# A change to a kernel

A Trainium2 kernel in raw Bass. Each change is traced through the code before it is run; then its result is given, and at the end why.

## The inputs

From the reference program:

~~~python
D_MODEL = 1024
BATCH = 1
SEQ = 1024
DEPTH = 1
DEC_BATCH = 8
DEC_SEQ = 1
PAST_LEN = 8192
PAGE_SIZE = 128
N_META = 16
MIX_WIDTH = D_MODEL
CONV_CH = MIX_WIDTH // 2
CONV_WIDTH = 3
RET_HEADS = 4
QK_DIM = (MIX_WIDTH // 2) // RET_HEADS
V_DIM = (MIX_WIDTH // 2) // RET_HEADS
RET_WIDTH = RET_HEADS * V_DIM
CHUNK = 128
D_FF = 4 * D_MODEL
ROPE_BASE = 10000.0
EPS = 1e-6
IN_WIDTHS = (CONV_CH, CONV_CH, CONV_CH, RET_HEADS * QK_DIM, RET_HEADS * QK_DIM, RET_WIDTH, RET_WIDTH)
IN_TOTAL = sum(IN_WIDTHS)
SPLITS = tuple(int(s) for s in np.cumsum(IN_WIDTHS)[:-1])
kernel_name = "hymba_conv_retention_decode_step"
_drawn_inputs = setup_inputs
def setup_inputs(seed: int = 0) -> dict:
    key = jax.random.key(seed)
    ks = jax.random.split(key, 16)
    f32 = jnp.float32
    return {
        "x_prompt": jax.random.normal(ks[0], (BATCH, SEQ, D_MODEL), f32),
        "x_sample": jax.random.normal(ks[1], (DEC_BATCH, DEC_SEQ, D_MODEL), f32),
        "cache_conv": jax.random.normal(ks[2], (DEPTH, DEC_BATCH, CONV_WIDTH - 1, CONV_CH), f32),
        "state_ret": 0.5 * jax.random.normal(ks[3], (DEPTH, DEC_BATCH, RET_HEADS, QK_DIM, V_DIM), f32),
        "meta_tokens": jax.random.normal(ks[4], (N_META, D_MODEL), f32),
        "norm_mix": 1.0 + 0.02 * jax.random.normal(ks[5], (DEPTH, D_MODEL), f32),
        "w_in": jax.random.normal(ks[6], (DEPTH, D_MODEL, IN_TOTAL), f32) * D_MODEL ** -0.5,
        "conv_w": jax.random.normal(ks[7], (DEPTH, CONV_WIDTH, CONV_CH), f32) * CONV_WIDTH ** -0.5,
        "w_out": jax.random.normal(ks[8], (DEPTH, MIX_WIDTH, D_MODEL), f32) * MIX_WIDTH ** -0.5,
        "norm_mlp": 1.0 + 0.02 * jax.random.normal(ks[9], (DEPTH, D_MODEL), f32),
        "w_up": jax.random.normal(ks[10], (DEPTH, D_MODEL, D_FF), f32) * D_MODEL ** -0.5,
        "w_down": jax.random.normal(ks[11], (DEPTH, D_FF, D_MODEL), f32) * D_FF ** -0.5,
        "norm_final": 1.0 + 0.02 * jax.random.normal(ks[12], (D_MODEL,), f32),
    }
def setup_inputs(seed=0):
    import zlib
    import numpy as np
    out = dict(_drawn_inputs(seed))
    spreads = {}
    factors = {'norm_mlp': 3.573, 'norm_final': 2.859}
    for name, (base, spread) in spreads.items():
        noise = np.random.default_rng([zlib.crc32(name.encode()), seed]).standard_normal(out[name].shape)
        drawn = base * np.exp(spread * noise) if base else spread * noise
        out[name] = __import__('jax').numpy.asarray(drawn.astype(out[name].dtype))
    for name, factor in factors.items():
        out[name] = (out[name] * factor).astype(out[name].dtype)
    return out
~~~

## The kernel

This version passes the check below. Parts that the changes do not touch are left out, as marked.

~~~python
from contextlib import ExitStack
import concourse.bass as bass
import numpy as np
from concourse import mybir
from concourse.alu_op_type import AluOpType as ALU
F32 = mybir.dt.float32
F32R = mybir.dt.float32r
ACT = mybir.ActivationFunctionType
P = 128
D = 1024
META = 16
SEQ = 1024
SAMPLES = 8
PAST = 8192
HEADS = 4
DFF = 4 * D
EPS = 1e-6
DK = 128
KT = D // P
PROMPT = META + SEQ
COLS = PROMPT + SAMPLES
# ... lines 22 to 27 stand in the diff
INUNITS = 6
CH = D // 2
SCALE = float(DK) ** -0.5
U0, C0, B0, Q0, K0, V0, G0 = (4 * i for i in range(7))
GMIX, GMLP, CW, CACHE = 0, KT, 2 * KT, 2 * KT + 12
PROWS = CACHE + SAMPLES * 2 * 4
GAM, GAMP, KDEC, KDECT = range(4)
G_IN = XT
G_HEAD = INUNITS * NT
G_OUT = G_IN + HEADS * G_HEAD
U_IN = KT
U_OUT = U_IN + HEADS * INUNITS
LOADS_OUT = [1 + 2 * HEADS] * 3 + [1]
HALF = (COLS - META) // 2
TQ = HALF // 2
# ... lines 43 to 46 left out
A_OP = ((0, 0), 1, (0, 1), 2, 0, (1, 1), 3)
BANK = (0, 1, 0, 1, 2, 1, 2)
# ... lines 49 to 65 left out
    c0 = META + HALF * half
# ... lines 67 to 97 left out
def program(nc, io):
    ctx = ExitStack()
    with ctx:
        place = [16512]
        def at(name, shape, dt, offset):
            return nc.alloc_sbuf_tensor_at(name, [P, *shape], dt, offset=offset)
        def region(size):
            here = place[0]
            place[0] = here + -(-size // 32) * 32
            assert place[0] <= 229344, place[0]
            return here
        def sem(name):
            return ctx.enter_context(nc.semaphore(name))
        W4 = 4 * COLS
# ... lines 112 to 122 left out
        k_rot = at("k_rot", [COLS], F32, o + XT * CH * 4)
# ... lines 124 to 129 left out
        OP = 4 * 4 * HALF
# ... lines 131 to 133 left out
        w2 = region(4 * 4096)
# ... lines 135 to 138 left out
        t = region(3 * W4 + XT * P * 4 + 2 * 4096)
        x_raw = at("x_raw", [3, D], F32, t)
        cu = at("cu", [COLS], F32, t)
        u_n = at("u_n", [COLS], F32, t + W4)
        o_tok = at("o_tok", [CHUNKS, P], F32, t + 2 * W4)
        q_dec = at("q_dec", [COLS], F32, t + 2 * W4 + XT * P * 4)
        state = at("state", [SAMPLES, P], F32, t + 3 * W4 + XT * P * 4)
        v_bc = at("v_bc", [SAMPLES, P], F32, t + 3 * W4 + XT * P * 4 + 4096)
        r1, r2 = region(8 * (START[0] + TW)), region(8 * (START[0] + TW))
        rot1 = at("rot1", [2, START[0] + TW], F32, r1)
# ... lines 149 to 158 stand in the diff
        hsc = at("hsc", [HEADS, 8], F32, region(128))
        ident_at = region(512)
        ident = at("ident", [P], F32, ident_at)
        ones = at("ones", [P], F32, region(512))
        prm = at("prm", [PROWS], F32, region(4 * PROWS))
        small = at("small", [104], F32, region(416))
        eps = small[:, 0:1]
        ssq_x, std_x, rstd_x = small[:, 1:10], small[:, 10:19], small[:, 19:28]
        ms_o, std_o, rstd_o = small[:, 28:38], small[:, 38:48], small[:, 48:58]
        k_smp = small[:, 58:66]
        ssq_f, std_f, rstd_f = small[:, 96:98], small[:, 100:102], small[:, 102:104]
        c_tail = at("c_tail", [HEADS, 2 + SAMPLES], F32, region(160))
        z0 = rstd_at
        O_END = o + 4 * OP
        S_LAST = z0 + 4 * OP
        S_NEXT = S_LAST + 4 * 2 * HALF
        assert S_NEXT + 4 * HALF <= ident_at
        OP_HI = (z0, a + 2 * OP, a, y, z0 + 2 * OP, y + 2 * OP, o)
        OP_LO = (z0 + OP, a + 3 * OP, a + OP, y + OP, z0 + 3 * OP, y + 3 * OP, o + OP)
# ... lines 178 to 181 left out
        r_all = at("r_all", [2, HALF], F32, S_LAST)
        b_one = at("b_one", [HALF], F32, S_NEXT)
        up_raw = [at(f"up_raw{s}", [2, KT, P], F32, w + 8192 * (1 - s)) for s in range(2)]
        o2 = o + 2 * OP
# ... lines 186 to 193 left out
        dn_raw = [at("dn_raw0", [4, 2, P], F32, w + OP), at("dn_raw1", [4, 2, P], F32, o2 + 12288)]
        dn_s = [at(f"dn_s{i}", [2, P], F32, w + OP + 4096 + 1024 * i if i < 3 else S_NEXT) for i in range(4)]
        assert OP + 4096 + 3072 <= 16384
        a1 = at("a1", [4, HALF], F32, o2)
        def mid_place(par, j, lo):
            at_q = 7 * par + j
            return (OP_LO if lo else OP_HI)[at_q // 2] + OP // 2 * (at_q % 2)
# ... lines 201 to 207 stand in the diff
                return SLOT[i // 2] + 2048 * (i % 2)
            if n == 1:
                return SECOND[i]
# ... lines 211 to 213 left out
        gain_f = at("gain_f", [D], F32, FREE[11])
        y_out = [at(f"y_out{s}", [D], F32, FREE[(12, 13, 9, 10)[s]]) for s in range(4)]
# ... lines 216 to 223 left out
            row, half = ACC[n][which]
            return hid[:, row, META + HALF * half:META + HALF * half + HALF]
        h_dram = nc.dram_tensor("h_dram", (P, KT, COLS - META), F32, kind="Internal").ap()
# ... lines 227 to 232 stand in the diff
        MAIN = bank[0:3]
        O_B, SC_B, KT_B, S_B, SMP_B = bank[3:8]
# ... lines 235 to 242 stand in the diff
        xT_done, xhi_done, xlo_done = sem("xT_done"), sem("xhi_done"), sem("xlo_done")
        ssqx_done, stdx_done, rstdx_done = sem("ssqx_done"), sem("stdx_done"), sem("rstdx_done")
        rx_moved, pack_ready = sem("rx_moved"), sem("pack_ready")
        rope_ready = sem("rope_ready")
        w_gained, w_high, w_ready = sem("w_gained"), sem("w_high"), sem("w_ready")
        main_done, main_read = sem("main_done"), sem("main_read")
# ... lines 249 to 254 stand in the diff
        smp_done, smp_read = sem("smp_done"), sem("smp_read")
        silu_done, vtail_ready = sem("silu_done"), sem("vtail_ready")
# ... lines 257 to 263 stand in the diff
        up_in, up_sums, up_high, up_ready = [sem("up_in0"), sem("up_in1")], sem("up_sums"), sem("up_high"), sem("up_ready")
        up_done, s1_done, x_copied, up_read = sem("up_done"), sem("s1_done"), sem("x_copied"), sem("up_read")
        up_scaled, mid_set, mid_sums = sem("up_scaled"), sem("mid_set"), sem("mid_sums")
        first_saved, rest_saved = [sem(f"first_saved{i}") for i in range(2)], [sem(f"rest_saved{i}") for i in range(2)]
        c22_saved, c21_saved = [sem(f"c22_saved{i}") for i in range(2)], [sem(f"c21_saved{i}") for i in range(2)]
        dn_in, dn_sums, dn_high, dn_ready = [sem("dn_in0"), sem("dn_in1")], sem("dn_sums"), sem("dn_high"), sem("dn_ready")
        dn_done, dn_read, a1_copied = sem("dn_done"), sem("dn_read"), sem("a1_copied")
        mid_in, mid_high, mid_ready = [sem(f"mid_in{j}") for j in range(7)], sem("mid_high"), sem("mid_ready")
        h_back, closed, gathered = [sem(f"h_back{i}") for i in range(4)], sem("closed"), sem("gathered")
        fT_done, fsq_done, fstd_done, frstd_done, f_ready = (sem(n) for n in (
            "fT_done", "fsq_done", "fstd_done", "frstd_done", "f_ready"))
        dve_own, passed = sem("dve_own"), sem("passed")
        def stores(passes, parity):
            return 16 * ((passes + 1 - parity) // 2)
        def wait_alone(engine, semaphore, value):
            engine.wait_ge(semaphore, value)
            engine.sem_inc(passed, 1)
        w_in_t = io["w_in"][0].rearrange("(k p) n -> p k n", p=P)
# ... lines 282 to 285 left out
        IN_TILES = [K0, Q0, U0, C0, G0, B0]
# ... lines 287 to 298 left out
        def unit(slot, ktiles):
            return w_raw[:, slot, :].rearrange("p (k n) -> p k n", k=ktiles)
        block = ctx.enter_context(nc.Block())
        @block.sync
        def _(sp):
            def load_x(i):
# ... lines 305 to 308 left out
                if i == 0:
                    sp.dma_start(x_raw[:, s, 0:CH], xp[0:P, 0:CH]).then_inc(x_half, 16)
                    sp.dma_start(ident[:, :], io["ident"]).then_inc(ident_in, 16)
                    sp.dma_start(unit(0, 2)[:, 0:1, :], w_in_t[:, 0:1, V0 * P:(V0 + 4) * P]).then_inc(wv_first, 16)
                    sp.dma_start(x_raw[:, s, CH:D], xp[0:P, CH:D]).then_inc(x_in[s], 16)
                    sp.dma_start(unit(0, 2)[:, 1:2, :], w_in_t[:, 1:2, V0 * P:(V0 + 4) * P]).then_inc(raw_in[0], 16)
# ... lines 315 to 320 left out
            def load_v(u):
                sp.dma_start(unit(u, 2), w_in_t[:, 2 * u:2 * u + 2, V0 * P:(V0 + 4) * P]).then_inc(raw_in[u], 16)
# ... lines 323 to 325 left out
            sp.dma_start(prm_raw[GMLP:GMLP + KT, :], io["norm_mlp"].rearrange("l (k p) -> (l k) p", p=P)).then_inc(prm_in, 16)
            sp.dma_start(prm_raw[CW:CW + 12, :], io["conv_w"].rearrange("l r (c p) -> (l r c) p", p=P)).then_inc(prm_in, 16)
            sp.dma_start(prm_raw[CACHE:PROWS, :], io["cache_conv"].rearrange("l b r (c p) -> (l b r c) p", p=P)).then_inc(prm_in, 16)
# ... lines 329 to 332 left out
            sp.dma_start(cosr[:, :], io["cos_t"]).then_inc(tab_in, 16)
            sp.dma_start(sinr[:, :], io["sin_t"]).then_inc(tab_in, 16)
            sp.dma_start(mask[:, :, :], io["mask_t"]).then_inc(tab_in, 16)
# ... lines 336 to 351 stand in the diff
            def load_up(u):
                for i in range(2):
                    c0 = P * (u + UNITS * i)
                    sp.dma_start(up_raw[u % 2][:, i, :, :], w_up_t[:, :, c0:c0 + P]).then_inc(up_in[u % 2], 16)
            def save_h(n):
                sp.wait_ge(h_done, 3 * n + 3)
                sp.dma_start(h_dram[:, n, :], hid[:, n, META:COLS]).then_inc(h_saved[n], 16)
# ... lines 359 to 370 left out
            for t in range(2):
                sp.wait_ge(std2_done, t + 1)
                sp.dma_start(s_dram.rearrange("(l t c) -> t l c", l=2, t=2)[t:t + 1, :, :], std_row[t][0:1, :, :]).then_inc(r_moved, 16)
            sp.wait_ge(r_moved, 32)
            sp.dma_start(std_col[0:86, :], s_dram.rearrange("(p c) -> p c", c=12)).then_inc(r_moved, 16)
# ... lines 376 to 382 stand in the diff
                sp.dma_start(m_dram[q, :, j, :], hid_half(j, 0)).then_inc((first_saved, c22_saved, c21_saved)[which][q % 2], 16)
            def store_sums(q):
                sp.wait_ge(mid_sums, 4 * q + 4)
# ... lines 386 to 449 left out
            for wi in range(NW):
# ... lines 451 to 458 left out
                        load_h(n + 1, i)
                if b > 1:
                    load_mids(wi)
# ... lines 462 to 468 stand in the diff
                if l is None:
                    for half in range(2):
                        r0 = HALF * half + c0
                        sp.dma_start(io["y_prompt"][0, r0:r0 + n, :], y[n * half:n * half + n, :]).then_inc(y_stored[i % 4], 16)
                elif l and c1 == HALF:
                    sp.dma_start(io["y_prompt"][0, HALF + c0:SEQ, :], y[0:n - SAMPLES, :]).then_inc(y_stored[i % 4], 16)
                    sp.dma_start(io["y_sample"].rearrange("b s d -> (b s) d"), y[n - SAMPLES:n, :]).then_inc(y_stored[i % 4], 16)
                elif i == len(FINAL) - 1:
                    r0 = HALF * l + c0
                    sp.dma_start(io["y_prompt"][0, r0:r0 + n, 0:CH], y[0:n, 0:CH]).then_inc(y_stored[i % 4], 16)
                else:
                    r0 = HALF * l + c0
                    sp.dma_start(io["y_prompt"][0, r0:r0 + n, :], y[0:n, :]).then_inc(y_stored[i % 4], 16)
# ... lines 482 to 484 left out
            sp.wait_ge(state_out, 16 * HEADS + 16)
            sp.wait_ge(S_out, 16 * HEADS + 16)
        @block.gpsimd
        def _(pool):
            g = nc.gpsimd
            def gain(slot, loaded, gtile, ktiles=KT, k0=0):
                pool.wait_ge(raw_in[slot], loaded)
# ... lines 492 to 497 left out
            pool.wait_ge(tab_in, 80)
# ... lines 499 to 587 left out
            def down_low(wi, i):
                n = dn_slot(wi)
                src = dn_raw[wi % 2][:, 2 * A_OP[i][0] + A_OP[i][1], :, :] if i in (0, 2, 5) else dn_s[A_OP[i]][:, :, :]
                pool.wait_ge(dn_high, 7 * wi + i + 1)
                g.tensor_tensor(dn_lo[n][i][:, :, :], src, dn_hi[n][i][:, :, :], ALU.subtract).then_inc(dn_ready, 1)
# ... lines 593 to 614 left out
        def _(act):
            s = nc.scalar
            def high(slot, dst_slot, used, dst=w_hi):
# ... lines 618 to 624 stand in the diff
                c0, c1 = tok(i)
                for hf in halves:
                    act.wait_ge(xT_done, 2 * i + hf + 1)
                    src = XT_B[i % 2][hf][:, :].rearrange("p (k c) -> p k c", c=P)[:, :, 0:rows_of(i)]
                    if i == XT - 1:
                        s.activation(x_end[:, 4 * hf:4 * hf + 4, 0:LAST], src, ACT.Copy)
                        s.activation(x_end[:, 4 * hf:4 * hf + 4, LAST:32], src[:, :, 0:32 - LAST], ACT.Copy)
                        for c0, c1, r0 in ENDS:
                            ins = s.activation(x_hi[:, 4 * hf:4 * hf + 4, c0:c1], src[:, :, r0:r0 + c1 - c0], ACT.Copy)
# ... lines 634 to 636 left out
            for i in range(XT):
                rows = rows_of(i)
                if i > 1:
                    x_high(i)
                if i == 0:
                    x_high(0, (0,))
                    act.wait_ge(prm_t, 1)
                    s.activation(prm[:, 0:KT], SMP_B[:, 0:KT], ACT.Copy).then_inc(prm_ready, 1)
                    act.wait_ge(prm_ready, 1)
                    for k in range(KT):
                        if k == 2:
                            x_high(0, (1,))
                        act.wait_ge(raw_in[k // 2] if k else wv_first, 16)
                        s.activation(wv_hi[:, k, :], unit(k // 2, 2)[:, k % 2, :], ACT.Copy, scale=prm[:, GMIX + k:GMIX + k + 1]).then_inc(w_high, 1)
                    act.wait_ge(prm_t, 2)
                    s.activation(prm[:, KT:PROWS], SMP_B[:, KT:PROWS], ACT.Copy).then_inc(prm_ready, 1)
# ... lines 653 to 656 left out
                s.activation(q_dec[0:rows, 0:D], x_raw[0:rows, i % 3, :], ACT.Square, accum_out=ssq_x[0:rows, i:i + 1]).then_inc(ssqx_done, 1)
# ... lines 658 to 660 left out
                s.activation(std_x[0:rows, i:i + 1], ssq_x[0:rows, i:i + 1], ACT.Sqrt, scale=1.0 / D, bias=eps[0:rows, :]).then_inc(stdx_done, 1)
            act.wait_ge(rstdx_done, XT)
            act.wait_ge(prm_t, 3)
            s.activation(r_rows[0:XT, :], SMP_B[0:XT, 0:P], ACT.Copy).then_inc(prm_ready, 1)
            act.wait_ge(prm_ready, 3)
            act.dma_start(rx_dram[META:PROMPT].rearrange("(c p) -> c p", p=P), r_rows[0:CHUNKS, :]).then_inc(rx_moved, 16)
            for c0, c1, r0 in ENDS:
                act.dma_start(rx_dram[c0:c1].unsqueeze(0), r_rows[CHUNKS:XT, r0:r0 + c1 - c0]).then_inc(rx_moved, 16)
# ... lines 669 to 671 left out
            act.dma_start(rstd_b[:, :], rx_dram[0:COLS].unsqueeze(0).to_broadcast([P, COLS])).then_inc(rx_moved, 16)
            act.wait_ge(main_read, G_IN)
            act.dma_start(io["v_smp"], v[META:LAST, XT - 1, :]).then_inc(vs_out, 16)
            def retention(h, step):
                if step > 0:
                    c = step - 1
                    act.wait_ge(o_done, CHUNKS * h + c + 1)
# ... lines 679 to 689 stand in the diff
                    ins = s.activation(y_hi[:, k0:k1, l, :], y_raw[:, k0:k1, c0:c1], ACT.Copy)
                ins.then_inc(yhi_done, 1)
            def head(h, last):
                for n in range(INUNITS):
                    if n + 1 < INUNITS or not last:
                        act.wait_ge(w_gained, INUNITS * h + n + 2)
                    else:
                        act.wait_ge(raw_in[0], 16 * (LOADS_OUT[0] + 1))
                    high((n + 1) % 3 if n + 1 < INUNITS else 0, (n + 1) % 2, G_HEAD * h + (G_IN + NT * n))
                    for t in range(NT):
                        j = NT * n + t
                        if chunk_step(2 * j) is not None:
                            retention(h, chunk_step(2 * j))
                        if j == 4:
                            act.wait_ge(rot_added, 6 * h + 3)
# ... lines 705 to 711 stand in the diff
                            retention(h, chunk_step(2 * j + 1))
                        if j == 11:
                            act.wait_ge(state_new, h + 1)
                            act.dma_start(io["new_ret_sample"][0, :, bass.ds(h, 1), :, :].rearrange("b h d e -> d (b h) e"), state[:, :, :]).then_inc(state_out, 16)
                        if j == 12:
                            act.wait_ge(smp_done, 2 * h + 1)
                            s.activation(o_smp[:, :], SMP_B[:, 0:SAMPLES], ACT.Copy)
                            s.activation(sq_smp[:, :], SMP_B[:, 0:SAMPLES], ACT.Square).then_inc(smp_read, 1)
                            s.activation(std_o[:, 0:CHUNKS], ms_o[:, 0:CHUNKS], ACT.Sqrt, scale=1.0 / DK, bias=eps).then_inc(std_ready, 1)
                            act.wait_ge(S_ready, 9 * h + 9)
                            act.dma_start(io["new_ret_prompt"][0, 0, bass.ds(h, 1), :, :].rearrange("h d e -> (h d) e"), S[:, :]).then_inc(S_out, 16)
                        if j == 13:
                            act.wait_ge(smp_done, 2 * h + 2)
                            s.activation(std_smp[:, :], SMP_B[:, SAMPLES:2 * SAMPLES], ACT.Sqrt, scale=1.0 / DK, bias=eps).then_inc(smp_read, 1)
# ... lines 726 to 730 left out
                if last:
                    most, rest = ((0, HEADS - 1), (HEADS, KT)), ((HEADS - 1, HEADS),)
                    act.wait_ge(y_ready, 2 * h + 4)
# ... lines 734 to 743 left out
            s.activation(c_rows[0:2 + SAMPLES, :], SMP_B[0:2 + SAMPLES, :], ACT.Copy).then_inc(crows_ready, 1)
# ... lines 745 to 759 left out
            def op_split(i, k):
# ... lines 761 to 767 left out
                src = hid_half(n, 1 if i in (1, 4, 6) else 0)
# ... lines 769 to 814 left out
            def down_split(wi, i):
# ... lines 816 to 826 left out
                if i in (0, 2, 5):
                    act.wait_ge(dn_in[wi % 2], 64 * (wi // 2 + 1))
                    src = dn_raw[wi % 2][:, 2 * A_OP[i][0] + A_OP[i][1], :, :]
                else:
                    act.wait_ge(dn_sums, 4 * wi + A_OP[i] + 1)
                    src = dn_s[A_OP[i]][:, :, :]
# ... lines 833 to 903 left out
            for i in range(len(FINAL)):
                rows, count = final_rows(i), final_count(i)
# ... lines 906 to 924 left out
        def _(dve):
# ... lines 926 to 933 left out
            def read_v(i):
                rows = rows_of(i)
                dve.wait_ge(rstdx_done, i + 1)
                dve.wait_ge(main_done, i + 1)
                src = MAIN[i % 3][0:rows, :]
                if i == XT - 1:
# ... lines 940 to 943 left out
                    src = vt[0:rows, :]
                d.tensor_scalar(v[0:rows, i, :], src, rstd_x[0:rows, i:i + 1], None, ALU.mult).then_inc(main_read, 1)
            def row_rms(i):
                rows = rows_of(i)
# ... lines 948 to 950 left out
            def x_low(i, halves=(0, 1)):
                c0, c1 = tok(i)
                for hf in halves:
                    dve.wait_ge(xhi_done, 2 * i + hf + 1)
                    src = XT_B[i % 2][hf][:, :].rearrange("p (k c) -> p k c", c=P)[:, :, 0:rows_of(i)]
# ... lines 956 to 962 left out
            for i in range(XT):
                if i > 1:
                    x_low(i)
                if i == 0:
                    x_low(0, (0,))
                    for k in range(KT):
# ... lines 969 to 971 left out
                        d.scalar_tensor_tensor(out=wv_lo[:, k, :], in0=unit(k // 2, 2)[:, k % 2, :], scalar=prm[:, GMIX + k:GMIX + k + 1],
                                               in1=wv_hi[:, k, :], op0=ALU.mult, op1=ALU.subtract).then_inc(w_ready, 1)
# ... lines 974 to 984 left out
            def retention(h, step):
                if step == 0:
                    dve.wait_ge(Sinc_done, 9 * h + 1)
                    dve.wait_ge(S_out, 16 * h + 16)
                    d.tensor_copy(S[:, :], S_B[:, 0:P]).then_inc(S_ready, 1)
                elif step > 0:
                    dve.wait_ge(Sinc_done, 9 * h + step + 1)
                    dve.wait_ge(S_ready, 9 * h + step)
# ... lines 993 to 999 stand in the diff
                dve.wait_ge(yhi_done, count)
                for k0, k1 in parts:
                    d.tensor_tensor(y_lo[:, k0:k1, c0:c1], y_raw[:, k0:k1, c0:c1], y_hi[:, k0:k1, l, :], ALU.subtract).then_inc(ylo_done, 1)
            def head(h, last):
# ... lines 1004 to 1009 left out
                for n in range(INUNITS):
                    for t in range(NT):
# ... lines 1012 to 1019 left out
                        if j == 13:
                            dve.wait_ge(std_ready, h + 1)
                            mine(d.reciprocal(rstd_o[:, 0:CHUNKS], std_o[:, 0:CHUNKS]))
                            d.tensor_tensor(o_tok[:, :, :], o_tok[:, :, :], rstd_o[:, 0:CHUNKS].unsqueeze(2).to_broadcast([P, CHUNKS, P]), ALU.mult).then_inc(o_normed, 1)
                        if j == 15:
# ... lines 1025 to 1030 left out
                            for i, yb in enumerate((SC_B, KT_B)):
                                dve.wait_ge(yT_done, 2 * h + i + 1)
                                yr = y_raw[:, bass.ds(4 + h, 1), META + CH * i:META + CH * i + CH]
                                d.tensor_tensor(yr, yb.unsqueeze(1), yr, ALU.mult).then_inc(y_ready, 1)
# ... lines 1035 to 1038 left out
                        if n < 2:
                            sl = j % 2
                            if j >= 2:
                                dve.wait_ge(rot_added, 6 * h + (j - 1))
# ... lines 1043 to 1048 stand in the diff
                            dve.wait_ge(u_ready, 3 * h + t + 1)
                            d.tensor_tensor(cu[:, a0:a1], pb[:, 0:w], u_n[:, a0:a1], ALU.mult).then_inc(main_read, 1)
                        elif n == 4:
                            d.tensor_tensor(y_raw[:, bass.ds(4 + h, 1), a0:a1], pb[:, 0:TW].unsqueeze(1), rstd_b[:, a0:a1].unsqueeze(1), ALU.mult).then_inc(main_read, 1)
                        else:
                            if t == 0:
                                dve.wait_ge(gate_ready, h + 1)
                            yb = y_raw[:, bass.ds(h, 1), a0:a1]
                            d.tensor_tensor(yb, pb[:, 0:TW].unsqueeze(1), yb, ALU.mult).then_inc(main_read, 1)
                        if chunk_step(2 * j + 1) is not None:
                            retention(h, chunk_step(2 * j + 1))
# ... lines 1060 to 1066 stand in the diff
                            if j == 10:
                                last_b.then_inc(state_new, 1)
                        if j == 11:
                            def cw(r):
                                return prm[:, bass.ds(h + (CW + 4 * r), 1)]
                            def cache(r):
                                rows_ = prm[:, CACHE:PROWS].rearrange("p (b r c) -> p r c b", b=SAMPLES, r=2)
                                return rows_[:, r, bass.ds(h, 1), :]
# ... lines 1075 to 1083 left out
                            d.tensor_copy(c_tail[:, bass.ds(h, 1), :], cucols(PROMPT - 2, COLS)).then_inc(ctail_done, 1)
                            d.scalar_tensor_tensor(out=yp, in0=cucols(META, PROMPT), scalar=cw(2), in1=yp, op0=ALU.mult, op1=ALU.add)
                            d.scalar_tensor_tensor(out=ys, in0=cucols(PROMPT, COLS), scalar=cw(2), in1=ys, op0=ALU.mult, op1=ALU.add).then_inc(conv_done, 1)
# ... lines 1087 to 1129 left out
            def op_rest(i, k):
                n = k + 4 if i in (2, 6) else k
                dve.wait_ge(op_high[i], k + 1)
                src = hid_half(n, 1 if i in (1, 4, 6) else 0)
# ... lines 1134 to 1143 left out
            def up_low(u, i):
                dve.wait_ge(up_high, 7 * u + i + 1)
                if i in (0, 2, 5):
                    r, c = A_OP[i]
                    src = up_raw[u % 2][:, r, 4 * c:4 * c + 4, :]
                else:
                    src = (up_s if u else up_s0)[A_OP[i]][:, :].rearrange("p (k n) -> p k n", n=P)
# ... lines 1151 to 1188 left out
            r_cols = halves(r_all[:, :, :].rearrange("p l c -> p (l c)")[:, 0:HALF]), halves(r_all[:, :, :].rearrange("p l c -> p (l c)")[:, HALF:2 * HALF])
            def scaled(q, which):
                x = (b11, b22, b21, b12)[which]
                src = pair[0][:, :, 0:TQ] if q and which == 0 else x
                if which:
                    dve.wait_ge(up_read, 5 * q + which + 2)
# ... lines 1195 to 1201 stand in the diff
                c12 = hid_half(3, 1)
                if i == 0:
                    dve.wait_ge(mid_set, 4 * q + 4)
# ... lines 1205 to 1207 left out
                elif i == 1:
# ... lines 1209 to 1218 left out
            for q in range(UNITS):
                yb, zb = pair[1][:, :, 0:TQ], pair[2][:, :, 0:TQ]
                for i in range(7):
# ... lines 1222 to 1273 left out
                    if q == 0 and i == 3:
                        for k in range(4):
                            op_rest(6, k)
                        dve.wait_ge(r_moved, 48)
                        d.reciprocal(std_col[0:86, :], std_col[0:86, :]).then_inc(rstd2_done, 1)
# ... lines 1279 to 1288 left out
            def final_norm(i, part=None):
                rows, j = final_rows(i), i % 2
                if part in (None, 0, 2):
                    dve.wait_ge(fstd_done, i + 1)
# ... lines 1293 to 1299 stand in the diff
                    d.scalar_tensor_tensor(out=y_out[i % 4][0:rows, :].rearrange("p (h c) -> p h c", h=2), in0=final_bank(i)[0:rows, :, :],
                                           scalar=rstd_f[0:rows, j:j + 1], in1=gain_f[0:rows, :].rearrange("p (h c) -> p h c", h=2),
                                           op0=ALU.mult, op1=ALU.mult).then_inc(f_ready, 1)
                elif part < 2:
                    f0, f1 = CH * part, CH * part + CH
                    ins = d.scalar_tensor_tensor(out=y_out[i % 4][0:rows, f0:f1], in0=final_bank(i)[0:rows, part, :], scalar=rstd_f[0:rows, j:j + 1],
                                                 in1=gain_f[0:rows, f0:f1], op0=ALU.mult, op1=ALU.mult)
                    if part or i == len(FINAL) - 1:
                        ins.then_inc(f_ready, 1)
            def first_sums():
                dve.wait_ge(fsq_done, FIRST_LATE + 1)
                d.tensor_scalar(eps_p, ssq_p, 1.0 / D, EPS, ALU.mult, ALU.add).then_inc(frstd_done, 1)
            for q, (b, n, ts) in enumerate(DN):
# ... lines 1313 to 1315 left out
                for i in range(7):
                    src = half_bank(i)[:, 0:c1 - c0].unsqueeze(1) if len(ts) == 1 else pair[BANK[i]][:, :, 0:TQ]
# ... lines 1318 to 1366 left out
        def _(pe):
            m_ = nc.tensor
# ... lines 1369 to 1378 left out
            def transposes(i, ks=range(KT)):
                rows = rows_of(i)
# ... lines 1381 to 1392 left out
            def v_rows(i):
# ... lines 1394 to 1407 left out
                if i == 0:
                    for k in range(KT):
                        if k == 1:
                            transposes(0, range(4, KT))
                        if k == KT - 2:
                            pe.wait_ge(prm_in, 48)
                            m_.transpose(SMP_B[:, 0:PROWS], prm_raw[0:PROWS, :], ident[0:PROWS, 0:PROWS]).then_inc(prm_t, 1)
# ... lines 1415 to 1419 left out
                        if k:
                            pe.wait_ge(w_ready, k)
                            m_.matmul(out, x_hi[:, k - 1, c0:c1], wv_lo[:, k - 1, :], start=False, stop=False)
                    pe.wait_ge(w_ready, KT)
                else:
                    for k in range(KT):
                        m_.matmul(out, x_hi[:, k, c0:c1], wv_hi[:, k, :], start=k == 0, stop=False)
                        m_.matmul(out, x_lo[:, k, c0:c1], wv_hi[:, k, :], start=False, stop=False)
                        if k < KT - 1:
                            m_.matmul(out, x_hi[:, k, c0:c1], wv_lo[:, k, :], start=False, stop=False)
                m_.matmul(out, x_hi[:, KT - 1, c0:c1], wv_lo[:, KT - 1, :], start=False, stop=True).then_inc(main_done, 1)
            def keep_warm(n):
                for _ in range(n):
                    m_.matmul(MAIN[2][:, 0:P], ones[:, :], ones[:, :], start=True, stop=True)
            pe.wait_ge(const_set, 2)
# ... lines 1435 to 1441 stand in the diff
                v_rows(i)
                if i + 2 < XT:
                    transposes(i + 2)
                if i == XT - 2:
                    pe.wait_ge(rstdx_done, XT)
                    m_.transpose(SMP_B[0:XT, 0:P], rstd_x, ident[:, :]).then_inc(prm_t, 1)
            def w_pairs(slot, src_hi, src_lo, a0, a1, order=range(KT), width=P, n0=0, hi=w_hi, lo=w_lo):
                return [(hi[:, slot, width * k + n0:width * k + n0 + P], lo[:, slot, width * k + n0:width * k + n0 + P],
# ... lines 1450 to 1458 stand in the diff
                    vc = v[:, c, bass.ds(h * P, P)]
                    pe.wait_ge(masked, CHUNKS * h + c + 1)
                    pe.wait_ge(S_ready, 9 * h + c + 1)
                    if c:
# ... lines 1463 to 1480 stand in the diff
                    for t in range(NT):
                        j = NT * n + t
                        a0, a1 = unit_cols(n, t)
# ... lines 1484 to 1491 left out
                        if j == 12:
                            pe.wait_ge(state_new, h + 1)
                            pe.wait_ge(rot_added, 6 * h + 6)
# ... lines 1495 to 1497 left out
                        if j == 13:
                            pe.wait_ge(smp_read, 2 * h + 1)
                            m_.matmul(SMP_B[:, SAMPLES:2 * SAMPLES], ones[:, :], sq_smp[:, :], start=True, stop=True).then_inc(smp_done, 1)
# ... lines 1501 to 1509 left out
            pe.wait_ge(ctail_done, HEADS)
            pe.wait_ge(smp_read, 2 * HEADS)
# ... lines 1512 to 1584 left out
            def final_transposes(i, fs=range(KT), early=False):
# ... lines 1586 to 1600 left out
                for f in fs:
                    src = rest_f[:, f, :] if l is None else acc(f % 4, 2 * (f // 4) + l)[:, c0:c1]
# ... lines 1603 to 1672 left out
def kernel(**inputs):
# ... lines 1674 to 1676 left out
    arrays, io = {}, {}
# ... lines 1678 to 1681 left out
    for name, a in arrays.items():
        io[name[:-5]] = nc.dram_tensor(name, a.shape, mybir.dt.from_np(a.dtype), kind="ExternalInput").ap()
    for name, shape in _OUTS.items():
        io[name] = nc.dram_tensor(name + "_dram", shape, F32, kind="ExternalOutput").ap()
    io["v_smp"] = nc.dram_tensor("v_smp_dram", (SAMPLES, CH), F32, kind="Internal").ap()
# ... lines 1687 to 1689 left out
~~~

## The check

Each version is built for the chip and then run in the instruction-level simulator with its race detector on. The run must end, and the outputs must be finite and agree with the reference within bounds. A version can fail by a data race, a semaphore race, a deadlock, NaN or inf, wrong values, a read of memory that it has not written, or a refusal by the build. The simulator fills memory that was never written with NaN and refuses most reads of bytes that still belong to an earlier tile.

## Change 1, to the kernel above

~~~diff
--- before.py
+++ after.py
@@ -22,6 +22,7 @@
 XT = -(-COLS // P)
 LAST = COLS - (XT - 1) * P
 CHUNKS = XT - 1
+SQ = 32
 NT = 3
 TW = (COLS - META) // NT
 START = [META + TW * t for t in range(NT)]
@@ -149,10 +150,15 @@
         rot2 = at("rot2", [2, START[0] + TW], F32, r2)
         prm_raw = at("prm_raw", [P], F32, r2)
         c_rows = at("c_rows", [CH], F32, r1)
-        k_tok = at("k_tok", [2, P], F32, w + 3 * 4096)
-        s_msk = at("s_msk", [2, P], F32, w + 3 * 4096 + 1024)
-        v_tail = at("v_tail", [P], F32, w + 3 * 4096 + 2048)
-        o_smp, sq_smp, std_smp, r_smp = (at(n, [SAMPLES], F32, w + 3 * 4096 + 2560 + 32 * i) for i, n in enumerate(("o_smp", "sq_smp", "std_smp", "r_smp")))
+        k_tok = at("k_tok", [2, 4, P], F32, w + 3 * 4096)
+        spare = region(2048)
+        s_msk = at("s_msk", [2, P], F32, spare)
+        v_tail = at("v_tail", [P], F32, spare + 1024)
+        k_meta = at("k_meta", [P], F32, spare + 1536)
+        smp = region(128)
+        o_smp, sq_smp, std_smp, r_smp = (at(n, [SAMPLES], F32, smp + 32 * i) for i, n in enumerate(("o_smp", "sq_smp", "std_smp", "r_smp")))
+        kA_sq = at("kA_sq", [SQ + CH], F32, t + 2 * W4)
+        kB_sq = at("kB_sq", [CH], F32, t + 2 * W4 + 4 * (SQ + CH))
         S = at("S", [P], F32, region(512))
         mask = at("mask", [HEADS, P], F32, region(2048))
         dec = at("dec", [HEADS, P], F32, region(2048))
@@ -201,7 +207,7 @@
         m_hi = [[at(f"m_hi{p}_{j}", [2, HALF], F32R, mid_place(p, j, 0)) for j in range(7)] for p in range(2)]
         m_lo = [[at(f"m_lo{p}_{j}", [2, HALF], F32R, mid_place(p, j, 1)) for j in range(7)] for p in range(2)]
         m_raw = [[at(f"m_raw{p}_{j}", [2, HALF], F32, mid_place(p, j, 1)) for j in range(7)] for p in range(2)]
-        SECOND = [w, w + 2048, w + 4096, w + 6144, w2 + 14336, o2 + OP, region(2048)]
+        SECOND = [w, w + 2048, w + 4096, w + 6144, w2 + 14336, o2 + OP, spare]
         FREE = [mid_place(0, j, lo) for j in range(7) for lo in range(2)]
         def dn_place(n, i):
             if n == 0:
@@ -227,6 +233,8 @@
         s_dram = nc.dram_tensor("s_dram", (COLS - META,), F32, kind="Internal").ap()
         rx_dram = nc.dram_tensor("rx_dram", (COLS,), F32, kind="Internal").ap()
         r_dram = nc.dram_tensor("r_dram", (COLS - META,), F32, kind="Internal").ap()
+        kA_dram = nc.dram_tensor("kA_dram", (P, SQ + CH), F32, kind="Internal").ap()
+        kB_dram = nc.dram_tensor("kB_dram", (P, CH), F32, kind="Internal").ap()
         m_dram = nc.dram_tensor("m_dram", (UNITS, P, 7, HALF), F32, kind="Internal").ap()
         pair = [ctx.enter_context(nc.psum_tensor(f"pair{i}", [P, 2, 512], F32)) for i in range(4)]
         bank = [pair[i // 2][:, i % 2, :] for i in range(8)]
@@ -235,8 +243,9 @@
         XT_B = [(bank[3], bank[4]), (bank[5], bank[6])]
         x_in, x_half, wv_first = [sem(f"x_in{i}") for i in range(3)], sem("x_half"), sem("wv_first")
         raw_in = [sem(f"raw_in{i}") for i in range(4)]
-        ident_in, mix_in, prm_in, tab_in = sem("ident_in"), sem("mix_in"), sem("prm_in"), sem("tab_in")
-        vs_out, state_in, vbc_in, gain_in = sem("vs_out"), sem("state_in"), sem("vbc_in"), sem("gain_in")
+        ident_in, norm_in, prm_in, tab_in = sem("ident_in"), sem("norm_in"), sem("prm_in"), sem("tab_in")
+        vs_out, state_in = sem("vs_out"), sem("state_in")
+        kA_moved, kB_moved = sem("kA_moved"), sem("kB_moved")
         state_out, S_out, conv_out = sem("state_out"), sem("S_out"), sem("conv_out")
         y_stored = [sem(f"y_stored{i}") for i in range(4)]
         const_set, prm_t, prm_ready = sem("const_set"), sem("prm_t"), sem("prm_ready")
@@ -249,6 +258,7 @@
         rot_added, q_ready, u_ready, gate_ready = sem("rot_added"), sem("q_ready"), sem("u_ready"), sem("gate_ready")
         conv_done = sem("conv_done")
         score_done, masked, ktok_ready = sem("score_done"), sem("masked"), sem("ktok_ready")
+        k_turned = sem("k_turned")
         o_done, o_read, Sinc_done, S_ready = sem("o_done"), sem("o_read"), sem("Sinc_done"), sem("S_ready")
         std_ready, o_normed, yT_done, y_ready = sem("std_ready"), sem("o_normed"), sem("yT_done"), sem("y_ready")
         ksmp_ready, state_dec, state_new = sem("ksmp_ready"), sem("state_dec"), sem("state_new")
@@ -257,7 +267,7 @@
         yhi_done, ylo_done = sem("yhi_done"), sem("ylo_done")
         ctail_done, ctailT_done, crows_ready = sem("ctail_done"), sem("ctailT_done"), sem("crows_ready")
         xs_done, h_done, hsq_done, ssq_done = sem("xs_done"), sem("h_done"), sem("hsq_done"), sem("ssq_done")
-        sum_done, std2_done, r_moved, rstd2_done, r_in = sem("sum_done"), sem("std2_done"), sem("r_moved"), sem("rstd2_done"), sem("r_in")
+        sum_done, std2_done, r_moved, rstd2_done = sem("sum_done"), sem("std2_done"), sem("r_moved"), sem("rstd2_done")
         one_done, t1_done, t2_done, t3_done, t4_done = sem("one_done"), sem("t1_done"), sem("t2_done"), sem("t3_done"), sem("t4_done")
         op_high, op_low = [sem(f"op_high{i}") for i in range(7)], [sem(f"op_low{i}") for i in range(7)]
         h_saved = [sem(f"h_saved{n}") for n in range(KT)]
@@ -336,16 +346,34 @@
             sp.dma_start(dec[:, :, :], io["dec_t"]).then_inc(tab_in, 16)
             sp.dma_start(hsc[:, :, :], io["hsc_t"]).then_inc(tab_in, 16)
             sp.dma_start(io["new_conv_sample"][0, :, 0, :], io["cache_conv"][0, :, 1, :]).then_inc(conv_out, 16)
-            with sp.Fori(0, HEADS) as h:
+            def turn_first(h):
+                sp.wait_ge(k_turned, 2 * h + 1)
+                sp.dma_start(kA_dram, kA_sq[:, :]).then_inc(kA_moved, 16)
+            def turn_rest(h):
+                sp.wait_ge(kA_moved, 96 * h + 16)
+                sp.dma_start(k_meta[0:META, :].rearrange("r (b s) -> r b s", s=SQ),
+                             kA_dram[:, 0:SQ].rearrange("(b r) s -> r b s", b=4)[0:META, :, :]).then_inc(kA_moved, 16)
+                for j in range(4):
+                    sp.dma_start(k_tok[SQ * j:SQ * j + SQ, 0, :, :], kA_dram[:, SQ + P * j:SQ + P * j + P].rearrange("(b r) x -> r b x", b=4)).then_inc(kA_moved, 16)
+                sp.wait_ge(k_turned, 2 * h + 2)
+                sp.dma_start(kB_dram, kB_sq[:, :]).then_inc(kB_moved, 16)
+                sp.wait_ge(kB_moved, 80 * h + 16)
+                for j in range(4):
+                    sp.dma_start(k_tok[SQ * j:SQ * j + SQ, 1, :, :], kB_dram[:, P * j:P * j + P].rearrange("(b r) x -> r b x", b=4)).then_inc(kB_moved, 16)
+            for h in range(HEADS):
                 for n in range(INUNITS):
-                    wait_alone(sp, w_ready, INUNITS * h + (U_IN + n - 2))
-                    sp.dma_start(unit(n % 3, KT), w_in_t[:, :, bass.ds(h * P + IN_TILES[n] * P, P)]).then_inc(raw_in[n % 3], 16)
+                    sp.wait_ge(w_ready, INUNITS * h + (U_IN + n - 2))
+                    c0 = (h + IN_TILES[n]) * P
+                    sp.dma_start(unit(n % 3, KT), w_in_t[:, :, c0:c0 + P]).then_inc(raw_in[n % 3], 16)
                     if n == 3:
-                        wait_alone(sp, y_ready, 2 * h + 2)
-                        wait_alone(sp, state_out, 16 * h + 16)
+                        sp.wait_ge(y_ready, 2 * h + 2)
+                        sp.wait_ge(state_out, 16 * h + 16)
                         sp.wait_ge(vs_out, 16)
-                        sp.dma_start(state[:, :, :], io["state_ret"][0, :, bass.ds(h, 1), :, :].rearrange("b h d e -> d (b h) e")).then_inc(state_in, 16)
-                        sp.dma_start(v_bc[:, :, :], io["v_smp"][:, bass.ds(h * P, P)].unsqueeze(0).to_broadcast([P, SAMPLES, P])).then_inc(vbc_in, 16)
+                        sp.dma_start(state[:, :, :], io["state_ret"][0, :, h, :, :].rearrange("b d e -> d b e")).then_inc(state_in, 16)
+                        sp.dma_start(v_bc[:, :, :], io["v_smp"][:, h * P:h * P + P].unsqueeze(0).to_broadcast([P, SAMPLES, P])).then_inc(state_in, 16)
+                    if n == 4:
+                        turn_first(h)
+                turn_rest(h)
             def load_out(n):
                 sp.wait_ge(w_ready, U_OUT + n - 1)
                 sp.dma_start(unit(n % 2, KT), w_out_t[:, :, P * n:P * n + P]).then_inc(raw_in[n % 2], 16)
@@ -376,7 +404,7 @@
             sp.wait_ge(rstd2_done, 1)
             sp.dma_start(r_dram.rearrange("(p c) -> p c", c=12), std_col[0:86, :]).then_inc(r_moved, 16)
             sp.wait_ge(r_moved, 64)
-            sp.dma_start(r_all[:, :, :].rearrange("p l c -> p (l c)"), r_dram.unsqueeze(0).to_broadcast([P, COLS - META])).then_inc(r_in, 16)
+            sp.dma_start(r_all[:, :, :].rearrange("p l c -> p (l c)"), r_dram.unsqueeze(0).to_broadcast([P, COLS - META])).then_inc(r_moved, 16)
             def store_row(q, j):
                 which = (0, 6, 2).index(j)
                 sp.wait_ge(mid_set, 4 * q + which + 1)
@@ -462,7 +490,7 @@
                 if wi == 1:
                     store_sums(LASTU)
             sp.wait_ge(dn_done, 7 * (NW - 4))
-            sp.dma_start(gain_f[:, :], io["norm_final"].unsqueeze(0).to_broadcast([P, D])).then_inc(gain_in, 16)
+            sp.dma_start(gain_f[:, :], io["norm_final"].unsqueeze(0).to_broadcast([P, D])).then_inc(norm_in, 16)
             for i, (l, c0, c1) in enumerate(FINAL):
                 sp.wait_ge(f_ready, i + 1)
                 y, n = y_out[i % 4], c1 - c0
@@ -618,7 +646,7 @@
                 if used is not None:
                     act.wait_ge(main_done, used)
                 s.activation(dst[:, dst_slot, :], w_raw[:, slot, :], ACT.Copy).then_inc(w_high, 1)
-            act.dma_start(prm_raw[GMIX:GMIX + KT, :], io["norm_mix"].rearrange("l (k p) -> (l k) p", p=P)).then_inc(mix_in, 16)
+            act.dma_start(prm_raw[GMIX:GMIX + KT, :], io["norm_mix"].rearrange("l (k p) -> (l k) p", p=P)).then_inc(norm_in, 16)
             act.sem_inc(state_out, 16)
             act.sem_inc(S_out, 16)
             def x_high(i, halves=(0, 1)):
@@ -679,11 +707,16 @@
                     s.activation(o_tok[:, c, :], O_B[:, 0:P], ACT.Copy)
                     s.activation(O_B[:, P:2 * P], O_B[:, 0:P], ACT.Square, accum_out=ms_o[:, c:c + 1]).then_inc(o_read, 1)
                     act.wait_ge(o_read, CHUNKS * h + c + 1)
-                if step < CHUNKS:
-                    rows, kd = (META, KDECT) if step < 0 else (P, KDEC)
-                    wait_alone(act, score_done, 9 * h + step + 2)
-                    s.activation(k_tok[0:rows, step % 2, :], KT_B[0:rows, 0:P], ACT.Copy,
-                                 scale=hsc[0:rows, bass.ds(h, 1), kd:kd + 1].rearrange("p a b -> p (a b)")).then_inc(ktok_ready, 1)
+                if step in (-1, 2):
+                    part = 0 if step < 0 else 1
+                    if step < 0:
+                        wait_alone(act, kA_moved, 96 * h + 96)
+                        s.activation(k_meta[0:META, :], k_meta[0:META, :], ACT.Copy,
+                                     scale=hsc[0:META, bass.ds(h, 1), KDECT:KDECT + 1].rearrange("p a b -> p (a b)"))
+                    else:
+                        wait_alone(act, kB_moved, 80 * h + 80)
+                    s.activation(k_tok[:, part, :, :], k_tok[:, part, :, :], ACT.Copy,
+                                 scale=hsc[:, bass.ds(h, 1), KDEC:KDEC + 1].rearrange("p a b -> p (a b)")).then_inc(ktok_ready, 1)
             def y_high(parts, l):
                 c0, c1 = cols(l)
                 for k0, k1 in parts:
@@ -705,7 +738,7 @@
                             s.activation(k_smp, k_rot[:, PROMPT:COLS], ACT.Copy, scale=SCALE).then_inc(ksmp_ready, 1)
                             s.activation(v_tail[0:META, :].unsqueeze(1), v[0:META, XT - 1:XT, bass.ds(h * P, P)], ACT.Copy).then_inc(vtail_ready, 1)
                         if j == 5:
-                            wait_alone(act, state_in, 16 * h + 16)
+                            wait_alone(act, state_in, 32 * h + 32)
                             s.activation(state[:, :, :], state[:, :, :], ACT.Copy,
                                          scale=hsc[:, bass.ds(h, 1), GAM:GAM + 1].rearrange("p a b -> p (a b)")).then_inc(state_dec, 1)
                         if chunk_step(2 * j + 1) is not None:
@@ -993,7 +1026,7 @@
                     d.scalar_tensor_tensor(out=S[:, :], in0=S[:, :], scalar=hsc[:, bass.ds(h, 1), GAMP:GAMP + 1].rearrange("p a b -> p (a b)"),
                                            in1=S_B[:, 0:P], op0=ALU.mult, op1=ALU.add).then_inc(S_ready, 1)
                 if 0 <= step < CHUNKS:
-                    dve.wait_ge(score_done, 9 * h + step + 2)
+                    dve.wait_ge(score_done, CHUNKS * h + step + 1)
                     d.tensor_tensor(s_msk[:, step % 2, :].unsqueeze(1), SC_B[:, 0:P].unsqueeze(1), mask[:, bass.ds(h, 1), :], ALU.mult).then_inc(masked, 1)
             def y_low(parts, l, count):
                 c0, c1 = cols(l)
@@ -1043,6 +1076,13 @@
                             d.tensor_tensor(rot1[:, sl, 0:w], pb[:, 0:w], cosr[:, a0:a1], ALU.mult)
                             d.tensor_tensor(rot2[0:64, sl, 0:w], pb[64:128, 0:w], sinr[64:128, a0:a1], ALU.mult)
                             d.tensor_tensor(rot2[64:128, sl, 0:w], pb[0:64, 0:w], sinr[0:64, a0:a1], ALU.mult).then_inc(main_read, 1)
+                            if j == 3:
+                                d.transpose(kA_sq[:, 0:SQ], k_rot[:, 0:SQ])
+                                d.transpose(kA_sq[:, SQ:SQ + CH].rearrange("p (j c s) -> p c j s", j=4, s=SQ),
+                                            k_rot[:, META:META + CH].rearrange("p (c j s) -> p c j s", j=4, s=SQ)).then_inc(k_turned, 1)
+                            if j == 4:
+                                d.transpose(kB_sq[:, :].rearrange("p (j c s) -> p c j s", j=4, s=SQ),
+                                            k_rot[:, META + CH:PROMPT].rearrange("p (c j s) -> p c j s", j=4, s=SQ)).then_inc(k_turned, 1)
                         elif n == 2:
                             d.tensor_tensor(u_n[:, a0:a1], pb[:, 0:w], rstd_b[:, a0:a1], ALU.mult).then_inc(main_read, 1)
                         elif n == 3:
@@ -1060,7 +1100,7 @@
                         if 7 <= j < 11:
                             if j == 7:
                                 dve.wait_ge(state_dec, h + 1)
-                                dve.wait_ge(vbc_in, 16 * h + 16)
+                                dve.wait_ge(state_in, 32 * h + 32)
                                 dve.wait_ge(ksmp_ready, h + 1)
                             for b in (2 * j - 14, 2 * j - 13):
                                 last_b = d.scalar_tensor_tensor(out=state[:, b, :], in0=v_bc[:, b, :], scalar=k_smp[:, b:b + 1], in1=state[:, b, :], op0=ALU.mult, op1=ALU.add)
@@ -1195,7 +1235,7 @@
                 if q == 0:
                     if which == 0:
                         dve.wait_ge(x_copied, 1)
-                    dve.wait_ge(r_in, 16)
+                    dve.wait_ge(r_moved, 80)
                 d.scalar_tensor_tensor(out=x, in0=src, scalar=0.0, in1=r_cols[which % 2], op0=ALU.max, op1=ALU.mult).then_inc(up_scaled, 1)
             def mid_sum(q, i):
                 c11, t2, c21, t3, t1, t4, c22 = (hid_half(j, 0) for j in range(7))
@@ -1293,7 +1333,7 @@
                     d.reciprocal(rstd_f[0:rows, j:j + 1], std_f[0:rows, j:j + 1]).then_inc(frstd_done, 1)
                     dve.wait_ge(frstd_done, final_count(i))
                     if i == 0:
-                        dve.wait_ge(gain_in, 16)
+                        dve.wait_ge(norm_in, 32)
                     if i >= 4:
                         dve.wait_ge(y_stored[i % 4], 16 * Y_FREE[i])
                 if part in (None, 3):
@@ -1435,7 +1475,7 @@
             keep_warm(WARM[0])
             pe.wait_ge(ident_in, 16)
             transposes(0, range(4))
-            pe.wait_ge(mix_in, 16)
+            pe.wait_ge(norm_in, 16)
             m_.transpose(SMP_B[:, 0:KT], prm_raw[0:KT, :], ident[0:KT, 0:KT]).then_inc(prm_t, 1)
             keep_warm(WARM[1])
             for i in range(XT):
@@ -1450,9 +1490,9 @@
                          src_hi[:, k, a0:a1], src_lo[:, k, a0:a1]) for k in order]
             def retention(h, step):
                 if step == 0:
-                    pe.wait_ge(ktok_ready, 9 * h + 1)
+                    pe.wait_ge(ktok_ready, 2 * h + 1)
                     wait_alone(pe, vtail_ready, h + 1)
-                    m_.matmul(S_B[:, 0:P], k_tok[0:META, 1, :], v_tail[0:META, :], start=True, stop=True).then_inc(Sinc_done, 1)
+                    m_.matmul(S_B[:, 0:P], k_meta[0:META, :], v_tail[0:META, :], start=True, stop=True).then_inc(Sinc_done, 1)
                 elif step > 0:
                     c = step - 1
                     c0 = META + P * c
@@ -1463,18 +1503,15 @@
                         pe.wait_ge(o_read, CHUNKS * h + c)
                     m_.matmul(O_B[:, 0:P], s_msk[:, c % 2, :], vc, start=True, stop=False)
                     m_.matmul(O_B[:, 0:P], q_dec[:, c0:c0 + P], S[:, :], start=False, stop=True).then_inc(o_done, 1)
-                    pe.wait_ge(ktok_ready, 9 * h + c + 2)
-                    m_.matmul(S_B[:, 0:P], k_tok[:, c % 2, :], vc, start=True, stop=True).then_inc(Sinc_done, 1)
-                if step < 0:
-                    pe.wait_ge(y_ready, 2 * h + 2)
-                    pe.wait_ge(rot_added, 6 * h + 3)
-                    m_.transpose(KT_B[0:META, 0:P], k_rot[:, 0:META], ident[:, :]).then_inc(score_done, 1)
-                elif step < CHUNKS:
+                    if c == 4:
+                        wait_alone(pe, ktok_ready, 2 * h + 2)
+                    m_.matmul(S_B[:, 0:P], k_tok[:, c // 4, :, SQ * (c % 4):SQ * (c % 4) + SQ], vc, start=True, stop=True).then_inc(Sinc_done, 1)
+                if 0 <= step < CHUNKS:
                     c0 = META + P * step
                     if step == 0:
                         pe.wait_ge(q_ready, h + 1)
-                    m_.matmul(SC_B[:, 0:P], k_rot[:, c0:c0 + P], q_dec[:, c0:c0 + P], start=True, stop=True)
-                    m_.transpose(KT_B[:, 0:P], k_rot[:, c0:c0 + P], ident[:, :]).then_inc(score_done, 1)
+                        pe.wait_ge(y_ready, 2 * h + 2)
+                    m_.matmul(SC_B[:, 0:P], k_rot[:, c0:c0 + P], q_dec[:, c0:c0 + P], start=True, stop=True).then_inc(score_done, 1)
             def head(h, last):
                 for n in range(INUNITS):
                     pe.wait_ge(w_ready, INUNITS * h + (U_IN + n + 1))
~~~

### Trace

1. The diff, in order.
- Constant SQ=32.
- SBUF: `k_tok` grows to [2,4,P]. `s_msk`, `v_tail` and new `k_meta` go to `spare = region(2048)`. The four smp tiles go to a new region(128). `kA_sq` and `kB_sq` alias `o_tok`.
- `SECOND[6]` becomes `spare` instead of its own `region(2048)`.
- DRAM `kA_dram` and `kB_dram`.
- Semaphores: `norm_in` merges mix and gain, `state_in` absorbs vbc, `r_moved` absorbs r_in; new `kA_moved`, `kB_moved`, `k_turned`.
- SP: the head loop is unrolled, with `turn_first` and `turn_rest`.
- ACT: scaling of `k_tok` at steps -1 and 2; state wait 32h+32.
- DVE: `score_done` counts 8 per head; transposes at j=3 and j=4; changed state, r and gain waits.
- PE: `norm_in` wait; the `KT_B` transposes go; `k_meta` and strided `k_tok` become stationary operands.

2. Sizes. COLS=1048, XT=9, CHUNKS=8, TW=344, W4=4192, HALF=516, OP=8256. `kA_sq` takes 544*4=2176 B and `kB_sq` 2048 B, 4224 in all, inside the 4608 B before `q_dec`. `k_tok` takes 4096 B from w+12288 to w+16384, the fourth raw slot. Head loads use `unit(n % 3, KT)`, so they stay below it. V used that slot, but DVE read it in the V phase before any `k_turned`.

3. Are the transposed columns written? At j=3 DVE has passed `rot_added` 6h+2, two K units, covering columns 0..703; the transposes read up to 528. At j=4 it has passed 6h+3, all 1048. Both reads are covered.

4. Is the permutation right? VectorE transposes 32x32 blocks, as the Trainium skill's VectorE page states. `kA_sq[32b+r, 32+128j+32c+s]` is `k_rot[32b+s, 16+128c+32j+r]`. The gather puts it at `k_tok[32j+r, 0, b, 32c+s]`, which is token 32j+r of chunk c, feature 32b+s. The matmul slice `[:, part, :, 32c:32c+32]` walks b then s, features 0..127 in order. For chunk 7, part 1 and c%4=3 fit. For meta, `k_meta[r, 32b+s]` is `k_rot[32b+s, r]`, r<16. The values agree.

5. Counts. Head h raises `kA_moved` by one store, one meta gather and four gathers: 96. SP waits 96h+16 and ACT 96h+96. `kB_moved`: 16+64=80, waits 80h+16 and 80h+80. At h=0 these are 16/96 and 16/80; at h=3, 304/384 and 256/320. `ktok_ready` is 2 per head; PE waits 2h+1 at step 0 and 2h+2 at c=4. `score_done` is 8 per head on both sides. `state_in` is two DMAs, and both readers wait for 32h+32. `r_moved`: 32, 48, 64, 80 in turn. `norm_in`: 16 for PE, 32 for DVE, the second DMA far later. All agree.

6. Does an overwrite outrun a reader? `o_tok` chunk 0 is written at step 1, after ACT took `kA_moved` 96h+96 at step -1. Chunk 4 overlaps `kB_sq` and is written at step 5, after ACT's wait at step 2. For the next head, DVE overwrites `kA_sq` only after its `yT_done` waits at j=15, so PE has read `o_tok`. `k_tok` of head h+1 is written after `k_turned`, and DVE has already passed `Sinc_done` 9h+9. The DMA DRAM round trips each wait for the full count, the ordering the skill's DMA page asks for. These close.

7. Does removing PE step -1 lose a wait? `y_ready` 2h+2 moves to step 0, ahead of the `SC_B` write. `rot_added` for K now reaches PE through `k_turned`, the DMA and `ktok_ready`. SP reaches `turn_first` after `w_ready` 6h+10, met by early units, and `turn_rest` needs only DVE j=4. No cycle shows, though `chunk_step` is left out.

8. Is `spare` clear of its late neighbours? It now sits before `S`, inside the stretch from `z0 = rstd_at` to `ident_at`, where the second phase lays tiles. From t to old `ident_at`: 25376 (t) + 5760 (r1, r2) + 512 + 2048 + 2048 + 128 = 35872. S_NEXT + 4*HALF is z0 + 33024 + 4128 + 2064 = z0+39216. The old assert therefore forces `rstd_at` at least 3344 B before t. The name and alignment fit a single W4 tile of 4192 B there; the line is left out.

9. With 4192, `spare` = z0+4192+25376+5760 = z0+35328, ending at z0+37376. `r_all` is z0+33024 to z0+37152; `b_one` and `dn_s[3]` start at z0+37152. So `spare` lies over the last 1824 B of `r_all` and the first 224 B of `dn_s[3]`. Avoiding `r_all` would need at least 6016 B between `rstd_at` and t. The old `SECOND[6]`, a fresh region allocated after `ident`, overlapped neither. The asserts do not test this.

10. For the heads' tiles this aliasing is harmless: `s_msk`, `v_tail` and `k_meta` die before `r_all` is filled.

11. For `dn_lo[1][6]` it is not. `dn_lo[1][6]` would be z0+36352 to z0+37376, so its elements 200..255 are `dn_s[3]` elements 0..55. Pool writes it in `down_low` from `dn_s[3]` after `dn_high`, then the sums of a later wi rewrite `dn_s[3]`. The printed signals for that rewrite concern `dn_s` consumers, while PE may still read `dn_lo[1][6]`. Separately, `scaled(q, which)` reads `r_cols`, halves of `r_all`, for each q through the last unit. A prefetch of down weights into `spare` during those reads would race with them. The exact waits in `down_split` and the sums are left out.

12. Total space: the old end grows only by 128 B, as one 2048 region replaces another, plus smp. A build refusal is unlikely.

13. Weighing: the transposed-K path, its counts and its aliases close. The open fault is `SECOND[6] = spare`, laid over `r_all` and `dn_s[3]` by the byte sum, where writes by Pool meet reads by PE with no printed wait between them. It rests on one hidden region size. The forecast is a data race in the later MLP phase.

Verdict before the run: it fails with a data race (chance of passing: 40 in 100).

### Result

The version was refused by the build.

~~~text
AssertionError: matmul: the stationary operand (lhsT) lowers to [[1024, 128], [128, 4], [1, 32]], which must be a [K, M] pattern with exactly one free dimension (got 3 dims including the partition dim); slice or rearrange lhsT so its free dims merge (the compiler back end: "RHS AP can only have one free dimension")
  line 1406, in program: @block.tensor
  line 1545, in _: head(h, False)
  line 1528, in head: retention(h, chunk_step(2 * j + 1))
  line 1508, in retention: m_.matmul(S_B[:, 0:P], k_tok[:, c // 4, :, SQ * (c % 4):SQ * (c % 4) + SQ], vc, start=True, stop=True).then_inc(Sinc_done, 1)
~~~

## Why change 1 failed

Another version passed the same check. Against the failing version (the hunks that bear on the fault; one other is left out):

~~~diff
--- before.py
+++ after.py
@@ -150,13 +150,7 @@
         rot2 = at("rot2", [2, START[0] + TW], F32, r2)
         prm_raw = at("prm_raw", [P], F32, r2)
         c_rows = at("c_rows", [CH], F32, r1)
-        k_tok = at("k_tok", [2, 4, P], F32, w + 3 * 4096)
-        spare = region(2048)
-        s_msk = at("s_msk", [2, P], F32, spare)
-        v_tail = at("v_tail", [P], F32, spare + 1024)
-        k_meta = at("k_meta", [P], F32, spare + 1536)
-        smp = region(128)
-        o_smp, sq_smp, std_smp, r_smp = (at(n, [SAMPLES], F32, smp + 32 * i) for i, n in enumerate(("o_smp", "sq_smp", "std_smp", "r_smp")))
+        k_tok = at("k_tok", [CHUNKS, P], F32, w + 3 * 4096)
         kA_sq = at("kA_sq", [SQ + CH], F32, t + 2 * W4)
         kB_sq = at("kB_sq", [CH], F32, t + 2 * W4 + 4 * (SQ + CH))
         S = at("S", [P], F32, region(512))
@@ -354,12 +354,12 @@
                 sp.dma_start(k_meta[0:META, :].rearrange("r (b s) -> r b s", s=SQ),
                              kA_dram[:, 0:SQ].rearrange("(b r) s -> r b s", b=4)[0:META, :, :]).then_inc(kA_moved, 16)
                 for j in range(4):
-                    sp.dma_start(k_tok[SQ * j:SQ * j + SQ, 0, :, :], kA_dram[:, SQ + P * j:SQ + P * j + P].rearrange("(b r) x -> r b x", b=4)).then_inc(kA_moved, 16)
+                    sp.dma_start(kA_sq[SQ * j:SQ * j + SQ, SQ:SQ + CH].rearrange("r (b x) -> r b x", b=4), kA_dram[:, SQ + P * j:SQ + P * j + P].rearrange("(b r) x -> r b x", b=4)).then_inc(kA_moved, 16)
                 sp.wait_ge(k_turned, 2 * h + 2)
                 sp.dma_start(kB_dram, kB_sq[:, :]).then_inc(kB_moved, 16)
                 sp.wait_ge(kB_moved, 80 * h + 16)
                 for j in range(4):
-                    sp.dma_start(k_tok[SQ * j:SQ * j + SQ, 1, :, :], kB_dram[:, P * j:P * j + P].rearrange("(b r) x -> r b x", b=4)).then_inc(kB_moved, 16)
+                    sp.dma_start(kB_sq[SQ * j:SQ * j + SQ, :].rearrange("r (b x) -> r b x", b=4), kB_dram[:, P * j:P * j + P].rearrange("(b r) x -> r b x", b=4)).then_inc(kB_moved, 16)
             for h in range(HEADS):
                 for n in range(INUNITS):
                     sp.wait_ge(w_ready, INUNITS * h + (U_IN + n - 2))
@@ -708,14 +708,14 @@
                     s.activation(O_B[:, P:2 * P], O_B[:, 0:P], ACT.Square, accum_out=ms_o[:, c:c + 1]).then_inc(o_read, 1)
                     act.wait_ge(o_read, CHUNKS * h + c + 1)
                 if step in (-1, 2):
-                    part = 0 if step < 0 else 1
+                    c0, src = (0, kA_sq[:, SQ:SQ + CH]) if step < 0 else (4, kB_sq[:, :])
                     if step < 0:
                         wait_alone(act, kA_moved, 96 * h + 96)
                         s.activation(k_meta[0:META, :], k_meta[0:META, :], ACT.Copy,
                                      scale=hsc[0:META, bass.ds(h, 1), KDECT:KDECT + 1].rearrange("p a b -> p (a b)"))
                     else:
                         wait_alone(act, kB_moved, 80 * h + 80)
-                    s.activation(k_tok[:, part, :, :], k_tok[:, part, :, :], ACT.Copy,
+                    s.activation(k_tok[:, c0:c0 + 4, :].rearrange("p c (b s) -> p b c s", s=SQ), src.rearrange("p (b c s) -> p b c s", b=4, s=SQ), ACT.Copy,
                                  scale=hsc[:, bass.ds(h, 1), KDEC:KDEC + 1].rearrange("p a b -> p (a b)")).then_inc(ktok_ready, 1)
             def y_high(parts, l):
                 c0, c1 = cols(l)
@@ -1505,7 +1505,7 @@
                     m_.matmul(O_B[:, 0:P], q_dec[:, c0:c0 + P], S[:, :], start=False, stop=True).then_inc(o_done, 1)
                     if c == 4:
                         wait_alone(pe, ktok_ready, 2 * h + 2)
-                    m_.matmul(S_B[:, 0:P], k_tok[:, c // 4, :, SQ * (c % 4):SQ * (c % 4) + SQ], vc, start=True, stop=True).then_inc(Sinc_done, 1)
+                    m_.matmul(S_B[:, 0:P], k_tok[:, c, :], vc, start=True, stop=True).then_inc(Sinc_done, 1)
                 if 0 <= step < CHUNKS:
                     c0 = META + P * step
                     if step == 0:
~~~

The PE's new `retention` line passes `k_tok[:, c // 4, :, SQ * (c % 4):SQ * (c % 4) + SQ]` to `matmul` as the stationary operand. `k_tok` is `[2, 4, P]`, so one partition's row is 1024 elements. The slice takes four runs of 32 elements, 128 apart: `[[1024, 128], [128, 4], [1, 32]]`. The runs would merge only with a step of 32, so two free dimensions remain. The deciding rule comes from the message: lhsT must be a [K, M] pattern with exactly one free dimension. The traceback ends at that call, and the assertion stops the build.

The earlier kernel's `k_tok[:, c % 2, :]` was one run of 128, and the new `k_meta[0:META, :]` is too.

The repair declares `k_tok` as `[CHUNKS, P]` and passes `k_tok[:, c, :]`, which is 128 adjacent elements. The reordering moves to ACT: the gathers now land in `kA_sq` and `kB_sq`, and the scaling `activation` reads them as `"p (b c s) -> p b c s"` and writes `k_tok[:, c0:c0 + 4, :]` through `"p c (b s) -> p b c s"`. This cures the fault: each chunk's 128 features become adjacent, in the same b-then-s order.

On a chip. The build refuses this version, so no program exists and nothing reaches a chip.

The trace in hindsight. Step 4 went wrong. It wrote that the slice "walks b then s, features 0..127 in order" and closed on the values, assuming that the stationary side accepts such a walk. The declaration `[2, 4, P]` and the slice width 32 already give steps 128 and 1, which do not merge. Step 12 then called a build refusal unlikely after adding up space only; no step tested the operand's form.

The forecast race of steps 8 to 11 rests on an assumed 4192 B between `rstd_at` and `t`, on a line left out. The overlap and its race are not run, and a build refusal would precede them in any case. The repair removes `spare = region(2048)` from before `S`, but the place where the passing version allocates `spare` is not printed, so its run does not settle whether the overlap was real.

To carry over. When a change replaces a contiguous `lhsT` slice by one cut from a multi-dimensional tile, write out its [step, count] pairs and check that the free dimensions merge into one. The right element order alone does not make the operand legal.
